# A change to a kernel

A Trainium2 kernel in Tile. Each change is traced through the code before it is run; then its result is given, and at the end why.

## The inputs

From the reference program:

~~~python
D_MODEL = 1024
BATCH = 1
SEQ = 512
DEPTH = 2
CTX_LEN = 256
GRID_W = 64
N_EVEN = (DEPTH + 1) // 2
N_ODD = DEPTH // 2
EPS = 1e-6
MLA_HEADS = 8
QK_NOPE = 64
QK_ROPE = 32
QK_HEAD = QK_NOPE + QK_ROPE
V_HEAD = 64
Q_LORA = 384
KV_LORA = 256
ROPE_BASE = 10000.0
Q_BLOCK = 128
FNET_GROUPS = 4
FNET_GROUP_W = 128
FNET_W = FNET_GROUPS * FNET_GROUP_W
CONF_GROUPS = 4
CONF_W = 512
CONF_WIDTH = 31
SC_W = 512
SC_WIDTH = 3
D_FF = -(-8 * D_MODEL // (3 * 256)) * 256
EVEN_KV_END = Q_LORA + KV_LORA + QK_ROPE
EVEN_IN = EVEN_KV_END + FNET_W
EVEN_MIX = MLA_HEADS * V_HEAD + FNET_W
ODD_IN = 2 * CONF_W + 3 * SC_W
ODD_MIX = CONF_W + SC_W
kernel_name = 'hybrid_mla_fnet_conformer_shortconv_dit'
_drawn_inputs = setup_inputs
def setup_inputs(seed: int = 0) -> dict:
    key = jax.random.key(seed)
    keys = iter(jax.random.split(key, 40))
    def normal(shape, scale):
        return jax.random.normal(next(keys), shape, jnp.float32) * scale
    def gain(shape):
        return 1.0 + 0.05 * jax.random.normal(next(keys), shape, jnp.float32)
    E, O, L, D = N_EVEN, N_ODD, DEPTH, D_MODEL
    return {
        'x': normal((BATCH, SEQ, D), 1.0),
        'c': normal((BATCH, D), 1.0),
        'ctx': normal((BATCH, CTX_LEN, D), 1.0),
        'c_ctx': normal((D,), 1.0),
        'ada_w': normal((L, D, 6 * D), 0.5 * D ** -0.5),
        'ada_b': normal((L, 6 * D), 0.02),
        'norm1_g': gain((L, D)),
        'norm2_g': gain((L, D)),
        'ffn_w1': normal((L, D, D_FF), D ** -0.5),
        'ffn_w3': normal((L, D, D_FF), D ** -0.5),
        'ffn_w2': normal((L, D_FF, D), D_FF ** -0.5),
        'a_w_in': normal((E, D, EVEN_IN), D ** -0.5),
        'a_q_ln_g': gain((E, Q_LORA)),
        'a_kv_ln_g': gain((E, KV_LORA)),
        'a_w_uq': normal((E, Q_LORA, MLA_HEADS, QK_HEAD), Q_LORA ** -0.5),
        'a_w_uk': normal((E, KV_LORA, MLA_HEADS, QK_NOPE), KV_LORA ** -0.5),
        'a_w_uv': normal((E, KV_LORA, MLA_HEADS, V_HEAD), KV_LORA ** -0.5),
        'a_q_norm_g': gain((E, QK_HEAD)),
        'a_k_norm_g': gain((E, QK_HEAD)),
        'a_w_out': normal((E, EVEN_MIX, D), EVEN_MIX ** -0.5),
        'b_w_in': normal((O, D, ODD_IN), D ** -0.5),
        'b_conf_dw': normal((O, CONF_WIDTH, CONF_W), CONF_WIDTH ** -0.5),
        'b_conf_dw_b': normal((O, CONF_W), 0.02),
        'b_conf_ln_g': gain((O, CONF_W)),
        'b_conf_ln_b': normal((O, CONF_W), 0.02),
        'b_sc_dw': normal((O, SC_WIDTH, SC_W), SC_WIDTH ** -0.5),
        'b_w_out': normal((O, ODD_MIX, D), ODD_MIX ** -0.5),
    }
def setup_inputs(seed=0):
    import zlib
    import numpy as np
    out = dict(_drawn_inputs(seed))
    spreads = {}
    factors = {'ctx': 7.054,
     'c_ctx': 2.785,
     'a_q_ln_g': 8.0,
     'a_kv_ln_g': 8.0,
     'a_w_uq': 3.09,
     'a_w_uk': 3.393,
     'a_q_norm_g': 8.0,
     'a_k_norm_g': 8.0,
     'b_conf_dw_b': 8.0,
     'b_conf_ln_g': 49.45,
     'b_conf_ln_b': 122.67,
     'norm2_g': 5.574}
    for name, (base, spread) in spreads.items():
        noise = np.random.default_rng([zlib.crc32(name.encode()), seed]).standard_normal(out[name].shape)
        drawn = base * np.exp(spread * noise) if base else spread * noise
        out[name] = jnp.asarray(drawn.astype(out[name].dtype))
    for name, factor in factors.items():
        out[name] = (out[name] * factor).astype(out[name].dtype)
    return out
~~~

## The kernel

This version passes the check below. Parts that the changes do not touch are left out, as marked.

~~~python
from contextlib import ExitStack
import numpy as np
import concourse.bass as bass
import concourse.tile as tile
from concourse import mybir
from concourse._compat import with_exitstack
F32 = mybir.dt.float32
F32R = mybir.dt.float32r
BF16 = mybir.dt.bfloat16
AF = mybir.ActivationFunctionType
ALU = mybir.AluOpType
AX = mybir.AxisListType
PSUM = bass.MemoryType.PSUM
P = 128
D = 1024
KT = 8
S = 512
HS = 256
CT = 256
NK = CT + S
NH = 8
DH = 96
FF = 22
EPS = 1e-6
NPIN = 1
WU = (2, 0, 8, 9)
DR, CQK = 7, (4, 6, 7)
# ... lines 28 to 33 stand in the diff
ODD_ORDER = "s0 s1 m0 s2 m1 v0 row tk tc tq"
END_ORDER = "p1 p2 O n0 O n1 n2 O O O"
OA = 4
MIX_ORDER = "G0 G3 G2 C0 G1 C2 C3 C1"
SA0, SA1, SC, PU, RB, TB, AB = 1, 20, 15, 6, 3, 5, 2
W2CHUNKS = ((0, 8), (8, 8), (16, 6))
# ... lines 40 to 46 stand in the diff
    ("ada_b", 96), ("norm1", 16), ("norm2", 16), ("qln", 3), ("kvln", 2), ("qg", 1), ("kg", 1),
    ("dw", 124), ("dwb", 4), ("lng", 4), ("lnb", 4), ("scdw", 12),
):
    _VEC[_n] = (_off, _w)
    _off += _w
NVEC = _off
@with_exitstack
def tile_dit(
    ctx: ExitStack, tc: tile.TileContext,
    xT, ctxT, cc, ada, vecs, rows, rope, ident_in, dft128, dft,
    w_in0, w_cq, w_uq, w_uk, w_uv, w_out0, w_in1, w_out1, w1, w3, w13, w2, out,
):
    nc = tc.nc
    V, A, G, T = nc.vector, nc.scalar, nc.gpsimd, nc.tensor
    const = ctx.enter_context(tc.tile_pool(name="const", bufs=1))
    units = ctx.enter_context(tc.tile_pool(name="units", bufs=3))
    big = ctx.enter_context(tc.tile_pool(name="big", bufs=1))
    tmp = ctx.enter_context(tc.tile_pool(name="tmp", bufs=4))
    sm = ctx.enter_context(tc.tile_pool(name="sm", bufs=4))
    pp = ctx.enter_context(tc.tile_pool(name="pp", bufs=8, space=PSUM))
    uid = [0]
    def nm(base):
        uid[0] += 1
        return f"{base}_{uid[0]}"
    def ps(shape=(P, S)):
        return pp.tile([P, S], F32, tag="ps", name=nm("ps"))
    def t2k(n=S):
        return tmp.tile([P, n], F32, tag="t", bufs=TB, name=nm("t"))
    def slot(i, shape, dt=F32):
        return big.tile(shape, dt, tag=f"S{i}", name=nm(f"s{i}"))
    def f32(ap):
        return ap.bitcast(F32)
    def split(hi, lo, src, eng=None):
        A.copy(hi, src)
        (eng or V).tensor_sub(lo, src, f32(hi))
    def hilo():
        return (units.tile([P, D], F32R, tag="whi", bufs=UB, name=nm("whi")),
                units.tile([P, D], F32R, tag="wlo", bufs=UB, name=nm("wlo")))
    def unit(src, n, lo_eng=None, parts=P):
        raw = units.tile([P, D], F32, tag="wraw", bufs=RB, name=nm("wraw"))
        hi, lo = hilo()
        nc.sync.dma_start(raw[:, :n], src)
        split(hi[:, :n], lo[:, :n], raw[:, :n], lo_eng)
        return hi, lo
    def raw_unit(src, n):
        raw = units.tile([P, D], F32, tag="wraw", bufs=RB, name=nm("wraw"))
        nc.sync.dma_start(raw[:, :n], src)
        return raw
# ... lines 95 to 106 left out
    scb = const.tile([P, D], F32, name="scb")
    crow = units.tile([P, D], F32, tag="ada", bufs=AB, name="crow")
    nc.sync.dma_start(crow[0:1, :], cc[0:1, :])
    A.activation(crow[0:1, :], crow[0:1, :], AF.Silu)
    X = [const.tile([P, S], F32, name=f"x{k}") for k in range(KT)]
    for k in range(KT):
# ... lines 113 to 120 left out
    def rsqrt_small(dst, src, n):
        G.tensor_tensor(dst, src, nhalf.to_broadcast([P, n]), ALU.pow)
    def ada_tile(dst, idx, src, scv, raw=None, pin=False):
        if raw is None:
            raw = units.tile([P, D], F32, tag="ada", bufs=AB, name=nm("ada"))
            nc.sync.dma_start(raw, src)
        i = V.tensor_tensor_reduce(raw, raw, scv, 1.0, vc("ada_b", idx), ALU.mult, ALU.add, accum_out=dst)
# ... lines 128 to 130 left out
        if c % 2 and (c < 16 or 24 <= c < 40):
            g = vc("norm1", l * 8 + c // 2) if c < 16 else vc("norm2", l * 8 + (c - 24) // 2)
            A.activation(dst, dst, AF.Identity, scale=g, bias=g)
    mods = {}
    def ada_jobs(l, key, base, n, pin=True):
        m = const.tile([P, n], F32, name=f"m_{l}_{key}")
        mods[l, key] = m
        return [lambda j=j: ada_tile(m[:, j:j + 1], l * 48 + base + j, ada[l * 48 + base + j], scb, pin=pin)
# ... lines 139 to 144 left out
    def pump(n):
        for _ in range(min(n, len(bg))):
            bg.pop(0)()
    def rstd_1(stat_mms, n, count):
        nt = n // P
        st = ps()
        for t in range(nt):
            stat_mms(st[:, 2 * t:2 * t + 2], t)
        ms = sm.tile([P, 4], F32, tag="ms", name=nm("ms"))
        V.tensor_scalar(ms[:, :nt], st[:, 0:2 * nt:2], 1.0 / count, EPS, ALU.mult, ALU.add)
        r = sm.tile([P, 4], F32, tag="r", name=nm("r"))
# ... lines 156 to 164 left out
    def rb_copy(b, n):
        rb = tmp.tile([P, HS], F32, tag="rb", bufs=2, name=nm("rb"))
        A.copy(rb[:, :n], b[:, :n])
        return rb
    def norm_tile(xk, rb, gp, sh, hi, lo, full=None):
        n = xk.shape[-1]
        t = t2k()
        V.scalar_tensor_tensor(t[:, :n], xk, gp, rb, ALU.mult, ALU.mult)
        if full is not None:
            A.activation(full, t[:, :n], AF.Identity, bias=sh)
            split(hi, lo, full)
            return
        A.activation(hi, t[:, :n], AF.Identity, bias=sh)
        V.scalar_tensor_tensor(lo, t[:, :n], sh, f32(hi), ALU.add, ALU.subtract)
# ... lines 179 to 183 left out
    HALF = ((0, HS), (HS, S))
    class Norm:
        def __init__(self, sq, m, full=None):
            self.sq, self.m, self.dg, self.h, self.full, self.fslots = sq, m, {}, None, None, full
        def s1(self, i):
            a, b = HALF[i]
            self.dg[i] = rstd_1(acc_stats(accs[self.sq][:, a:b]), HS, D)
        def s2(self, i):
            if self.h is None:
                self.h = alloc_h()
                if self.fslots is not None:
                    self.full = [slot(i, [P, 4, S]) for i in self.fslots]
            self.rb = rb_copy(rstd_2(self.dg[i], HS), HS)
            self.tiles(i, 0, NK2)
        def s3(self, i):
            self.tiles(i, NK2, KT)
        def tiles(self, i, k0, k1):
            hh, hl = self.h
            a, b = HALF[i]
            for k in range(k0, k1):
                full = None if self.full is None else self.full[k // 4][:, k % 4, a:b]
                norm_tile(X[k][:, a:b], self.rb, scale_col(self.m)(k), shift_col(self.m)(k), hh(k, a, b), hl(k, a, b), full)
    delayed = []
    def later(n, fn):
        delayed.append([n, fn])
# ... lines 209 to 217 left out
    def residual(m, psum, gcol, a, b, sq):
        V.scalar_tensor_tensor(X[m][:, a:b], psum, gcol, X[m][:, a:b], ALU.mult, ALU.add)
        if sq is None:
            return
        if m == 0:
            accs[sq] = tmp.tile([P, S], F32, tag="acc", bufs=1, name=nm("acc"))
# ... lines 224 to 232 left out
    def warm(n, src):
        for _ in range(n):
            T.matmul(wps[:, :P], ones, src[:, :P], start=True, stop=True)
    acc0 = tmp.tile([P, S], F32, tag="acc", bufs=1, name="acc0")
    for k in range(KT):
        q = acc0 if k == 0 else t2k()
        tc.keep_in_program_order(A.activation(q, X[k], AF.Square))
        if k > 0:
            warm(WU[0] if k < KT - 1 else WU[1], X[k])
            V.tensor_add(acc0, acc0, q)
    for i in range(2):
        tc.keep_in_program_order(A.copy(scb[:, i * S:(i + 1) * S], cps[i]))
# ... lines 245 to 247 left out
    wkr = slot("6a", [P, KT, 2, 32], F32R)
    sccb = slot("6b", [P, D])
# ... lines 250 to 254 left out
    for k in range(KT):
        apair = slot((11, 12, 13)[k % 3], [P, 2, D])
        for s in range(2):
            nc.sync.dma_start(apair[:, s, :], ada[2 * k + s])
        raw = units.tile([P, D], F32, tag="wraw", bufs=RB, name=nm("wraw"))
        nc.sync.dma_start(raw[:, :800], w_in0[k])
        parts = ((wkv[k // 4][:, k % 4], raw[:, :256]), (wkr[:, k], raw[:, 256:288]), (wfn[k // 2][:, k % 2], raw[:, 288:800]))
        def hi_parts():
            for d, r in parts:
                A.copy(d[:, 0, :], r)
        def lo_parts():
            for d, r in parts:
                (G if d is parts[1][0] else V).tensor_sub(d[:, 1, :], r, f32(d[:, 0, :]))
# ... lines 268 to 271 left out
        if k == 0:
            r0 = rstd_1(acc_stats(acc0), S, D)
# ... lines 274 to 278 left out
            fn_ps = [ps() for _ in range(4)]
# ... lines 280 to 283 left out
        if k in CQK:
            cqw[len(cqw)] = unit(w_cq[len(cqw)], D)
        if k == 0:
            lo_parts()
            rb0 = tmp.tile([P, S], F32, tag="acc", bufs=1, name="rb0")
            A.copy(rb0, b)
        st, sp = k == 0, k == KT - 1
        for i in range(2):
            mm3(kv_ps[i], wkvt(k, 0, i), wkvt(k, 1, i), h_hi(k), h_lo(k), st, sp)
        mm3(kr_ps[:32], wkvt(k, 0, 2), wkvt(k, 1, 2), h_hi(k), h_lo(k), st, sp)
        for i in range(4):
            c = slice(i * P, (i + 1) * P)
            mm3(fn_ps[i], wfn[k // 2][:, k % 2, 0, c], wfn[k // 2][:, k % 2, 1, c], h_hi(k), h_lo(k), st, sp)
    kr = const.tile([P, 6, 32], F32, name="kr")
    def kr_tok(p, t0, nt):
        kT = t2k()
        A.copy(kT[:32, :nt * P], p[:32, :nt * P])
        o = ps()
        def piece(t):
            T.transpose(o[:, t * 32:(t + 1) * 32], kT[:32, t * P:(t + 1) * P], ident[:32, :32])
            if t == nt - 1:
                V.tensor_copy(kr[:, t0:t0 + nt, :].rearrange("p t c -> p (t c)"), o[:, :nt * 32])
        return [lambda t=t: piece(t) for t in range(nt)]
    drips = []
    def drip(n=1):
        for _ in range(min(n, len(drips))):
            drips.pop(0)()
# ... lines 311 to 313 left out
    r_kv = sm.tile([P, 6], F32, tag="r_kv", bufs=1, name="r_kv")
    r_q = sm.tile([P, 4], F32, tag="r_q", bufs=1, name="r_q")
    def evac_lat(psums, n, hi, lo, gname, r_dst, count):
        sqt = []
        for i, p in enumerate(psums):
# ... lines 319 to 322 left out
            else:
                sqt.append(q)
            g = vc(gname, i)
            A.activation(hi[i], p[:, :n], AF.Identity, scale=g)
            if lo is None:
                continue
            V.scalar_tensor_tensor(lo[i], p[:, :n], g, f32(hi[i]), ALU.mult, ALU.subtract)
        nt = n // P
        st = ps()
        def piece(t, i):
            T.matmul(st[:, 2 * t:2 * t + 2], sqt[i][:, t * P:(t + 1) * P], ones[:, 0:2],
                     start=(i == 0), stop=(i == len(sqt) - 1))
            if t == nt - 1 and i == len(sqt) - 1:
                ms = sm.tile([P, 4], F32, tag="ms", name=nm("ms"))
                V.tensor_scalar(ms[:, :nt], st[:, 0:2 * nt:2], 1.0 / count, EPS, ALU.mult, ALU.add)
# ... lines 338 to 342 left out
    for i in range(4):
        A.copy(xf[:, i, :], fn_ps[i])
# ... lines 345 to 370 left out
    A.activation(sccb, sccb, AF.Silu)
    cx = slot(13, [P, KT, CT])
# ... lines 373 to 375 left out
    def ctx_ada(k, s):
        def f():
            if k == 2:
                ada_tile(cm[:, 2 * k + s:2 * k + s + 1], 2 * k + s, ada[2 * k + s], sccb, pin=True)
                return
            if s == 0:
                cst["a"] = slot((11, 12, None, 14, 2, 3, 2, 3)[k], [P, 2, D])
                nc.sync.dma_start(cst["a"], ada[2 * k:2 * k + 2].rearrange("s p d -> p s d"))
            ada_tile(cm[:, 2 * k + s:2 * k + s + 1], 2 * k + s, None, sccb, cst["a"][:, s, :], pin=True)
        return f
    def ctx_sq(k):
        def f():
            if k == 0:
                cst["acc"] = tmp.tile([P, S], F32, tag="acc", bufs=1, name="cacc")
# ... lines 390 to 395 left out
    def ctx_s1():
        cst["dg"] = rstd_1(acc_stats(cst["acc"][:, :CT]), CT, D)
    def ctx_s2():
        cst["rb"] = rb_copy(rstd_2(cst["dg"], CT), CT)
    def ctx_h(k):
        def f():
            if k == 0:
                cst["h"] = [slot(i, [P, KT, CT], F32R) for i in (2, 3)]
# ... lines 404 to 407 left out
    def cq_unit(i):
        def f():
            wh, wl = cqw.get(i) or unit(w_cq[i], D)
            p = ps()
            for k in range(KT):
                c = slice(k * P, (k + 1) * P)
                mm3(p, wh[:, c], wl[:, c], h_hi(k), h_lo(k), k == 0, k == KT - 1)
                if i > 0 or k > DR:
                    drip()
            cq_ps.append(p)
        return f
    ada_c = [ctx_ada(k, s) for k in range(KT) for s in range(2)]
    csq = [ctx_sq(k) for k in range(KT)]
    cjobs = csq[:4] + ada_c[:4] + csq[4:] + ada_c[4:8] + [ctx_s1] + ada_c[8:12] + [ctx_s2] + ada_c[12:]
    cjobs += [ctx_h(k) for k in range(KT)]
# ... lines 423 to 428 left out
    def out_proj(w_src, nk, hi, lo, gcol, sq, nxt=None):
        ust = {}
        pm = 8 // nk
        def step(m, a, b, k0=0, k1=nk):
            def f():
                if m // pm not in ust:
                    ust[m // pm] = unit(w_src[m // pm], D)
# ... lines 436 to 439 left out
                for k in range(k0, k1):
                    c = slice(((m % pm) * nk + k) * P, ((m % pm) * nk + k + 1) * P)
                    mm3(p, wh[:, c], wl[:, c], hi(k, a, b), lo(k, a, b), k == 0, k == nk - 1)
# ... lines 443 to 445 left out
        if nxt is None:
# ... lines 447 to 449 left out
        steps = early + [step(m, 0, S, nk - 1 if m < len(early) else 0) for m in range(h)] + [step(m, 0, HS) for m in range(h, 8)]
        tail = [step(m, HS, S) for m in range(h, 8)]
        tail.insert(a2, lambda: nxt.s2(0))
        tail.insert(a1, lambda: nxt.s1(0))
        return steps + tail + [lambda: nxt.s3(0)]
# ... lines 455 to 457 left out
    def f_load():
        fst["cs"] = slot(8, [P, 4, 512])
        nc.sync.dma_start(fst["cs"], dft)
        fst["d"] = tmp.tile([P, HS], F32, tag="rb", bufs=2, name="dft128")
        nc.sync.dma_start(fst["d"], dft128)
        fst["fa"] = slot(0, [P, 2, 4, 256])
    def f_a(g, tt):
        def f():
            for t in (tt, tt + 1):
                p = ps()
                T.matmul(p[:, :256], xf[:, g, t * P:(t + 1) * P], fst["d"], start=True, stop=True)
                A.copy(fst["fa"][:, g % 2, t, :], p[:, :256])
                drip()
        return f
    def f_b(g, s):
        def f():
# ... lines 474 to 482 left out
            A.copy(q[:, :255], p[:, c])
            y = t2k()
            A.copy(y[:, 0:257:256], pc[:, 0:257:256])
            V.tensor_sub(y[:, 1:256], pc[:, 1:256], q[:, :255])
            V.tensor_add(y[:, 257:512][:, ::-1], pc[:, 1:256], q[:, :255])
            split(yf_h[:, g, :], yf_l[:, g, :], y)
        return f
    fsteps = [f_load]
    for g in range(5):
        for s in range(2):
            if g < 4:
                fsteps.append(f_a(g, 2 * s))
            if g > 0:
                fsteps.append(f_b(g - 1, s))
# ... lines 497 to 499 left out
    def kr_prep(t0, nt):
        def f():
            ksq = t2k()
            n = nt * 32
            src = kr[:, t0:t0 + nt, :]
            V.tensor_mul(ksq[:, :n].rearrange("p (t c) -> p t c", c=32), src, src)
            V.reduce_sum(krs[:, t0:t0 + nt], ksq[:, :n].rearrange("p (t c) -> p t c", c=32), axis=AX.X)
            V.tensor_scalar(krs[:, t0:t0 + nt], krs[:, t0:t0 + nt], DH * EPS, None, ALU.add)
            if t0 == 0:
# ... lines 509 to 522 left out
    def k_load():
        kst["uk"] = unit(w_uk, D)
    def v_load():
        kst["uv"] = unit(w_uv, D)
# ... lines 527 to 530 left out
    def kv_a(t):
        def f():
# ... lines 533 to 540 left out
            A.activation(q, kp, AF.Square, scale=rc)
            ss = sm.tile([P, NH], F32, tag="ss", name=nm("ss"))
            V.reduce_sum(ss, q.rearrange("p (h c) -> p h c", c=64), axis=AX.X)
            V.tensor_scalar(ss, ss, krs[:, t:t + 1], 1.0 / DH, ALU.add, ALU.mult)
            rh = sm.tile([P, NH], F32, tag="rh", name=nm("rh"))
# ... lines 546 to 548 left out
    def kv_v(t):
        def f():
# ... lines 551 to 557 left out
            A.activation(vh[t], vp.rearrange("p (h c) -> p h c", c=64), AF.Identity, scale=rc)
        return f
    def kv_b(t):
        def f():
            kp, rh = kst[t]
            rs = sm.tile([P, NH], F32, tag="rs", name=nm("rs"))
            V.tensor_scalar(rs, rh, r_kv[:, t:t + 1], None, ALU.mult)
            if ktok[t // 2] is None:
# ... lines 566 to 573 left out
    def q_load():
        u = slot(1, [P, 2, 768])
        nc.sync.dma_start(u, w_uq[0:2].rearrange("i p c -> p i c"))
        kst["uq"] = [u[:, 0, :], u[:, 1, :], raw_unit(w_uq[2], 768)]
    def q_a(t):
        def f():
            uq = kst["uq"]
            tc_ = slice(t * P, (t + 1) * P)
            ss = sm.tile([P, NH], F32, tag="ss", name=nm("ss"))
            qps = []
            for hf in range(2):
# ... lines 585 to 588 left out
                qps.append(p)
                q = t2k()
                A.activation(q[:, :384], p[:, :384], AF.Square, scale=r_q[:, t:t + 1])
                V.reduce_sum(ss[:, hf * 4:hf * 4 + 4], q[:, :384].rearrange("p (h c) -> p h c", c=DH), axis=AX.X)
            V.tensor_scalar(ss, ss, 1.0 / DH, EPS, ALU.mult, ALU.add)
            rh = sm.tile([P, NH], F32, tag="rh", name=nm("rh"))
# ... lines 595 to 597 left out
    def q_b(t):
        def f():
            qps, rh = kst["q", t]
            rs = sm.tile([P, NH], F32, tag="rs", name=nm("rs"))
            V.tensor_scalar(rs, rh, r_q[:, t:t + 1], None, ALU.mult)
            if qtok[t // 2] is None:
# ... lines 604 to 619 left out
    def ctx_proj():
# ... lines 621 to 623 left out
        for i in range(2):
            for k in range(KT):
                mm3(kvc_ps[i][:, :CT], wkvt(k, 0, i), wkvt(k, 1, i),
                    hc_h[:, k, :], hc_l[:, k, :], k == 0, k == KT - 1)
        for k in range(KT):
            mm3(krc_ps[:32, :CT], wkvt(k, 0, 2), wkvt(k, 1, 2), hc_h[:, k, :], hc_l[:, k, :], k == 0, k == KT - 1)
# ... lines 630 to 641 left out
    A.copy(identr, ident)
    def a_alloc():
        for i in (2, 13):
            kt = slot(i, [P, 2048], F32R)
            kTt.append(kt[:, :2 * NK].rearrange("p (s c) -> p s c", s=2))
            if i == 2:
                ost["nmx"] = kt[:, 2 * NK:2 * NK + 388].rearrange("p (t c) -> p t c", t=4)
                G.memset(f32(ost["nmx"]), 0.0)
            G.memset(f32(kTt[-1][96:97, 0, :]), 1.0)
        ost["qT"] = slot(14, [P, 2, 2, S], F32R)
        p5 = slot(5, [P, 2, D])
        ost["pb"] = [None, p5[:, 0], None, p5[:, 1], None, slot("6b", [P, D])]
    ost = {}
    def tr_evac(dst, o, n, p, g):
        A.activation(dst[0:96, 0, o:o + n], p[:96, :n], AF.Identity, scale=g)
        V.scalar_tensor_tensor(dst[0:96, 1, o:o + n], p[:96, :n], g, f32(dst[0:96, 0, o:o + n]),
                               ALU.mult, ALU.subtract)
# ... lines 659 to 675 left out
    def a_max(h, tp):
        def f():
            kT, qT = kTt[h % 2], ost["qT"][:, h % 2]
            if tp == 0:
                ost["mx", h] = sm.tile([P, 8], F32, tag="mx", name=nm("mx"))
# ... lines 681 to 690 left out
            if tp == 1:
                V.tensor_max(mx[:, 0:4], mx[:, 0:4], mx[:, 4:8])
                V.tensor_scalar(ost["nmx"][:, :, 96], mx[:, 0:4], -1.0, None, ALU.mult)
        return f
    def a_row(h):
        def f():
# ... lines 697 to 700 left out
            A.copy(qT[96:97, 0, :], p[96:97, :])
        return f
    def a_score(h, tp):
        def f():
            kT, qT = kTt[h % 2], ost["qT"][:, h % 2]
            raw = ost["pb"][(3 * h + tp) % 6]
            if raw is None:
                raw = units.tile([P, D], F32, tag="wraw", bufs=RB, name=nm("praw"))
            for s in range(2):
# ... lines 710 to 715 left out
                A.activation(raw[:, s * S:(s + 1) * S], p, AF.Exp, scale=float(DH) ** -0.5)
            ost["p", h, tp] = raw
        return f
    def a_av(j, tp):
        def f():
# ... lines 721 to 733 left out
            if tp == 2:
                ost["sr", j] = t2k()
                A.copy(ost["sr", j], su)
                ost["or"] = t2k()
                A.copy(ost["or"], p)
        return f
    def a_nrm(j, i):
        def f():
            if i == 0:
                st = ps()
                for t in range(4):
                    T.matmul(st[:, 2 * t:2 * t + 2], ost["sr", j][:, t * P:(t + 1) * P], sel, start=True, stop=True)
                r = sm.tile([P, 8], F32, tag="rs", name=nm("rs"))
                V.reciprocal(r, st[:, 0:8])
                ost["r"] = r
            elif i == 1:
# ... lines 750 to 754 left out
            else:
                if j % 2 == 0:
                    o_t.append(slot((9, 10)[j // 2], [P, 2, 2, S], F32R))
                d = o_t[j // 2][:, j % 2]
                V.tensor_mul(ost["or"], ost["or"], ost["rb"])
                split(d[:, 0, :], d[:, 1, :], ost["or"])
# ... lines 761 to 767 left out
    for h in range(NH):
        made = {f"s{i}": a_score(h, i) for i in range(3)}
        if h + 1 < NH:
            made.update(m0=a_max(h + 1, 0), m1=a_max(h + 1, 1), row=a_row(h + 1))
        if h + 2 < NH:
            made.update(tq=a_trq(h + 2), tk=a_trk(h + 2, 2, 4), tc=a_trk(h + 2, 0, 2))
        j = h // 2
        made.update({f"v{i}": a_av(j, i) for i in range(3)})
        if j > 0:
            made.update({f"p{i}": a_av(j - 1, i) for i in range(3)})
            made.update({f"n{i}": a_nrm(j - 1, i) for i in range(3)})
        asteps += [made[x] for x in (EVEN_ORDER, ODD_ORDER)[h % 2].split() if x in made]
    g1s = ada_jobs(0, "g1", 16, 8)
    s2s = ada_jobs(0, "s2", 24, 16)
    weave(pre, (g1s + s2s)[:SA0])
    weave(asteps, (g1s + s2s)[SA0:SA1])
    n2_0 = Norm("n2_0", mods[0, "s2"])
    def mix(i):
        def f(k, a, b):
# ... lines 787 to 793 stand in the diff
            raw = raw_unit(src, D)
            u = slot(i, [P, 2, D], F32R)
            split(u[:, 0, :], u[:, 1, :], raw)
            head.append((u[:, 0, :], u[:, 1, :]))
        return head
    oout = out_proj(w_out0, 8, mix(0), mix(1), mods[0, "g1"], "n2_0", n2_0)
    end = {f"p{i}": a_av(NH // 2 - 1, i) for i in range(3)}
    end.update({f"n{i}": a_nrm(NH // 2 - 1, i) for i in range(3)})
    last, pos = [], 0
    for x in END_ORDER.split():
        if x == "O":
            last.append(oout[pos])
            pos += 1
        else:
            last.append(end[x])
    weave(last, (g1s + s2s)[SA1:])
    head0 = head_units(0)
    for f in oout[pos:]:
        f()
    def proj(srcs, nrm, done, first=3, lo_eng=None, head=(), mid=None):
        hh, hl = nrm.h
        n = len(srcs)
        head = list(head)
        head += [unit(s, D, lo_eng) for s in srcs[len(head):first]]
        pss = [ps() for _ in range(first)]
        def mm(u, k, a, b):
            c = slice(k * P, (k + 1) * P)
            wh, wl = head[u]
            mm3(pss[u][:, a:b], wh[:, c], wl[:, c], hh(k, a, b), hl(k, a, b), k == 0, k == KT - 1)
        for k in range(KT):
            for u in range(first):
                mm(u, k, 0, HS)
            if k == PH[0]:
                nrm.s1(1)
# ... lines 828 to 841 stand in the diff
                mm3(p, wh[:, c], wl[:, c], hh(k), hl(k), k == 0, k == KT - 1)
            done(i, p)
    def ffn(l, nrm, head, sq_next=None, make_next=None):
        gt = {}
        held = {}
        def done(i, p):
            f = i // 2
            if i % 2 == 0:
                s = t2k()
                A.activation(s, p, AF.Silu)
                held[f] = s
                return
            g = t2k()
            V.tensor_mul(g, p, held.pop(f))
            if f in (4, 5):
                gt[f] = slot(("6a", "6b")[f % 2], [P, 2, S], F32R)
            elif f % 2 == 0:
                d = slot(4 + f // 2, [P, 2, 2, S], F32R)
                gt[f], gt[f + 1] = d[:, 0], d[:, 1]
            split(gt[f][:, 0, :], gt[f][:, 1, :], g)
            pump(2)
        proj(ffn_srcs(l), nrm, done, NF, head=head)
        g2 = mods[l, "g2"]
        for mt in range(KT):
            chunks = [unit(w2[l, mt, :, a:a + n, :], n * P) for a, n in W2CHUNKS]
            p = ps()
            nxt = None
            if mt == KT - 1 and make_next is not None:
                pump(len(bg))
                nxt = make_next()
            for hf, (a, b) in enumerate(((0, S),) if mt < KT - 1 else HALF):
                for ci, ((wh, wl), (k0, n)) in enumerate(zip(chunks, W2CHUNKS)):
                    for kk in range(n):
                        f = k0 + kk
                        c = slice(kk * P, (kk + 1) * P)
                        mm3(p[:, a:b], wh[:, c], wl[:, c], gt[f][:, 0, a:b], gt[f][:, 1, a:b], f == 0, f == FF - 1)
                        if nxt is not None and hf == 1 and f in FH:
                            (nxt.s1, nxt.s2)[FH.index(f)](0)
                residual(mt, p[:, a:b], g2[:, mt:mt + 1], a, b, sq_next)
                if sq_next is None:
                    nc.sync.dma_start(out[mt, :, a:b], X[mt][:, a:b])
            pump(2)
# ... lines 884 to 900 stand in the diff
            f = i // 2
            if i % 2 == 0:
                s = t2k()
                A.activation(s, p, AF.Silu)
                held[f] = s
                return
            g = t2k()
# ... lines 908 to 913 stand in the diff
            V.tensor_sub(lo4[:, :, a], lo4[:, :, a], lo4[:, :, b])
# ... lines 915 to 1025 stand in the diff
    bg.extend(ada_jobs(1, "s2", 24, 16))
    bg.extend(ada_jobs(1, "g2", 40, 8))
    n1_1 = ffn(0, n2_0, head0, "n1_1",
               lambda: Norm("n1_1", mods[1, "s1"]))
    cbuf = slot(12, [P, 2, 1028])
    sc_h = slot(13, [P, 4, S], F32R)
    sc_l = slot(14, [P, 4, S], F32R)
    cf = {}
    st1 = {}
    cq_ = []
    gq_ = []
    def cpump(n):
        for i in range(n):
            if not cq_:
                return
            q = cq_[i % min(2, len(cq_))]
            q.pop(0)()
            if not q:
                cq_.remove(q)
    def gpump(n):
        for _ in range(min(n, len(gq_))):
            gq_.pop(0)[1]()
    def conv_jobs(j, cp):
# ... lines 1049 to 1054 left out
        def first():
            A.activation(acc, cp[:, 0:S], AF.Identity, scale=vec[:, o:o + 1], bias=vc("dwb", j))
        def tap(dst, src, w):
            V.scalar_tensor_tensor(dst, cp[:, w:w + S], vec[:, o + w:o + w + 1], src, ALU.mult, ALU.add)
        def gtap(w):
            d = part if w == nd else cbuf[:, w % 2, 516:516 + S]
            A.activation(d, cp[:, w:w + S], AF.Identity, scale=vec[:, o + w:o + w + 1])
            if w > nd:
                G.tensor_add(part, part, d)
# ... lines 1064 to 1070 left out
        jobs = [first]
        for w in range(1, nd):
            jobs.append(lambda w=w: tap(st1["acc", j] if w == 30 else acc, acc, w))
        if ng:
            jobs.append(merge)
        jobs.append(lambda: later(2, lambda: ln(j)))
        return jobs
    def ln(j):
# ... lines 1079 to 1081 left out
        V.scalar_tensor_tensor(acc, p, -1.0 / P, acc, ALU.mult, ALU.add)
        q = t2k()
        A.activation(q, acc, AF.Square)
        def s1():
            dg = rstd_1(acc_stats(q), S, P)
            later(1, lambda: s2(dg))
        def s2(dg):
            V.tensor_mul(acc, acc, rstd_2(dg, S))
            y = t2k()
            A.activation(y, acc, AF.Silu, scale=vc("lng", j), bias=vc("lnb", j))
            cf[j] = slot((4, 5, "6a", 7)[j], [P, 2, S], F32R)
            split(cf[j][:, 0, :], cf[j][:, 1, :], y)
        later(1, s1)
    order = [(x, int(g[1])) for g in MIX_ORDER.split() for x in ("ga" if g[0] == "G" else "cxb")]
    uidx = {"a": 0, "g": 4, "b": 8, "c": 12, "x": 16}
    def done1(i, p):
# ... lines 1098 to 1102 left out
        elif kind == "a":
            cp = slot((4, 5, "6a", 7)[j], [P, 542])
            G.memset(cp[:, 0:15], 0.0)
            G.memset(cp[:, 527:542], 0.0)
            V.tensor_mul(cp[:, 15:527], p, st1["g"])
            cq_.append(conv_jobs(j, cp))
        elif kind == "c":
            s = t2k()
            A.copy(s, p)
            st1["c"] = s
        elif kind == "x":
            u = cbuf[:, 0, 0:514]
            G.memset(u[:, 0:1], 0.0)
            G.memset(u[:, 513:514], 0.0)
            V.tensor_mul(u[:, 1:513], p, st1["c"])
            o = _VEC["scdw"][0] + 3 * j
            y = t2k()
            A.activation(y, u[:, 0:512], AF.Identity, scale=vec[:, o:o + 1])
            V.scalar_tensor_tensor(y, u[:, 1:513], vec[:, o + 1:o + 2], y, ALU.mult, ALU.add)
            V.scalar_tensor_tensor(y, u[:, 2:514], vec[:, o + 2:o + 3], y, ALU.mult, ALU.add)
            st1["y"] = y
        else:
            y = t2k()
            V.tensor_mul(y, p, st1["y"])
            split(sc_h[:, j, :], sc_l[:, j, :], y)
        cpump(PU)
        gpump(GU)
        tick()
    proj([w_in1[uidx[k] + j] for k, j in order], n1_1, done1, lo_eng=G)
    g1b = mods[1, "g1"]
    for f in out_proj(w_out1[1], 4, lambda k, a, b: sc_h[:, k, a:b], lambda k, a, b: sc_l[:, k, a:b], g1b, None):
        f()
        cpump(PU)
        gpump(GU)
# ... lines 1137 to 1147 stand in the diff
    ang = np.concatenate([(t // 64).astype(np.float32)[:, None] * inv, (t % 64).astype(np.float32)[:, None] * inv], -1)
    rope = np.concatenate([np.cos(ang), np.sin(ang)], -1).astype(np.float32)
    rope = rope.reshape(4, P, 32).transpose(1, 0, 2)
    i = np.arange(P)
    a = 2 * np.pi * np.outer(i, i) / P
    d128 = (np.concatenate([np.cos(a), np.sin(a)], 1) / np.sqrt(P)).astype(np.float32)
    a = 2 * np.pi * (np.outer(np.arange(S), np.arange(257)) % S) / S
    dft = (np.concatenate([np.cos(a), np.sin(a[:, 1:256])], 1) / np.sqrt(S)).astype(np.float32)
    return rope, d128, dft.reshape(4, P, 512).transpose(1, 0, 2), np.eye(P, dtype=np.float32)
def _unit_cols(w, m):
    k, n = w.shape
    return w.reshape(k // P, P, n // m, m).transpose(2, 1, 0, 3).reshape(n // m, P, (k // P) * m)
def kernel(**inputs):
    import concourse.bacc as _bacc
    from concourse.bass_utils import run_bass_kernel_spmd as _run
    v = {k: np.asarray(a) for k, a in inputs.items()}
    def cols(a):
        return a.reshape(-1, P).T
# ... lines 1166 to 1170 left out
    ada = v["ada_w"].reshape(2, D, 48, P).transpose(0, 2, 3, 1)[:, ordr].reshape(96, P, D)
# ... lines 1172 to 1183 left out
    def out_units(w):
        return w.reshape(2, 4, P, 4, 2, P).transpose(0, 3, 2, 4, 1, 5).reshape(2, 4, P, D)
    w1, w3 = (np.stack([_unit_cols(v[k][l], P) for l in range(2)]) for k in ("ffn_w1", "ffn_w3"))
    arrays = {
# ... lines 1188 to 1190 left out
        "ada": ada,
# ... lines 1192 to 1202 left out
        "w1": w1, "w3": w3,
        "w13": np.concatenate([w3[1:, NPL:, :, 512:], w1[1:, NPL:], w3[1:, NPL:, :, :512]], 3),
        "w2": np.stack([_unit_cols(v["ffn_w2"][l], P).reshape(8, P, FF, P) for l in range(2)]),
# ... lines 1206 to 1208 left out
    for name, a in arrays.items():
        a = np.ascontiguousarray(a)
        feed[f"in_{name}"] = a
        args.append(nc.dram_tensor(f"in_{name}", a.shape, mybir.dt.from_np(a.dtype), kind="ExternalInput").ap())
    args.append(nc.dram_tensor("out_0", (8, P, S), F32, kind="ExternalOutput").ap())
# ... lines 1214 to 1217 left out
    return np.ascontiguousarray(got.reshape(D, S).T)[None]
~~~

## The check

Each version is built for the chip and then run in the instruction-level simulator with its race detector on. The run must end, and the outputs must be finite and agree with the reference within bounds. A version can fail by a data race, a semaphore race, a deadlock, NaN or inf, wrong values, a read of memory that it has not written, or a refusal by the build. The simulator fills memory that was never written with NaN and refuses most reads of bytes that still belong to an earlier tile. Tile gives a tile its slot at its first write; tiles of one tag take their slots in the order in which the code first writes them, while other ready work may be reordered; a deadlock over slots is found when the kernel is built. The race detector takes semaphore waits and drains, with what follows from them, as order. Queue order serves between TensorE's matmuls and transposes, except in the row-tile case below; on another engine it does not order a compute instruction's write after an earlier compute instruction's read, whatever the distance. It also counts as data races, when nothing orders them, two engines on one PSUM bank and 32-partition quadrant, reads included; two matmuls from different row tiles of one tiling mode into one bank and quadrant; and two Pool instructions in which different Q7 cores both read or both write the same 16 partitions, the cores being counted from each operand's start partition. A wait on an engine's compute instruction covers its earlier compute instructions. Most reads of SBUF or PSUM bytes last written under another tensor's name are refused, padding included.

## Change 1, to the kernel above

~~~diff
--- before.py
+++ after.py
@@ -28,6 +28,7 @@
 GT, GU = (3, 4, 7, 5), 4
 OH = {8: (5, 1, 2), 4: (2, 1, 2)}
 FH = (5, 14)
+TS = 3
 PH = (2, 3)
 HU, NF, NK2 = (14, 13, 8), 5, 5
 EVEN_ORDER = "m0 p1 p2 s0 m1 s1 s2 n0 tk row n1 n2 tq tc"
@@ -40,7 +41,7 @@
 SEGS = ((0, 8), (8, 7), (15, 7))
 NPL = 3
 UB = 5
-SL = (1,)
+BLK = {1: tuple(range(NPL, FF))}
 _VEC = {}
 _off = 0
 for _n, _w in (
@@ -787,7 +788,7 @@
             return (yf_h, yf_l)[i][:, k, a:b] if k < 4 else o_t[(k - 4) // 2][:, k % 2, i, a:b]
         return f
     def ffn_srcs(l):
-        return [w[l, f] for f in range(NPL if l in SL else FF) for w in (w1, w3)]
+        return [w[l, f] for f in range(NPL if l in BLK else FF) for w in (w1, w3)]
     def head_units(l):
         head = []
         for i, src in zip(HU, ffn_srcs(l)):
@@ -828,14 +829,14 @@
             if k == PH[1]:
                 nrm.s2(1)
                 nrm.s3(1)
-        if mid is not None:
-            mid()
         for u in range(first):
             for k in range(KT):
                 mm(u, k, HS, S)
             done(u, pss[u])
         for i in range(first, n):
             wh, wl = unit(srcs[i], D, lo_eng)
+            if i == n - 1 and mid is not None:
+                mid()
             p = ps()
             for k in range(KT):
                 c = slice(k * P, (k + 1) * P)
@@ -884,17 +885,25 @@
         if nxt is not None:
             nxt.s3(0)
         return nxt
-    TSL = (11, 12, 5, 7)
-    GSL = (4, 6, 13, 14)
-    def ffn_strassen(l, nrm, head):
+    TSL = ((9, 10, 11, 12), (11, 12, 5, 7))
+    GSL = ((4, 6, 5, 7), (4, 6, 13, 14))
+    RSL = ((13, 14), (8, 9))
+    def ffn_blocks(l, nrm, head, sq_next=None, make_next=None):
         gt, held, st = {}, {}, {}
         left, right = (0, HS), (HS, S)
+        blk = BLK[l]
+        def wblk(f):
+            return w13[l - 1, f - NPL]
+        def sum_tile(i):
+            if i % 3 == 0:
+                return slot(10, [P, D])
+            return units.tile([P, D], F32, tag="ada", bufs=AB, name=nm("s13"))
         def gslot(f):
             i = next(f - a for a, n in SEGS if a <= f < a + n)
-            if GSL[i // 2] == 6:
+            if GSL[l][i // 2] == 6:
                 gt[f] = slot(("6a", "6b")[i % 2], [P, 2, S], F32R)
             elif i % 2 == 0:
-                d = slot(GSL[i // 2], [P, 2, 2, S], F32R)
+                d = slot(GSL[l][i // 2], [P, 2, 2, S], F32R)
                 gt[f], gt[f + 1] = d[:, 0], d[:, 1]
             return gt[f]
         def done(i, p):
@@ -908,6 +917,7 @@
             V.tensor_mul(g, p, held.pop(f))
             d = gslot(f)
             split(d[:, 0, :], d[:, 1, :], g)
+            pump(2)
         def forms():
             lo4, hi4 = nrm.full
             a, b = slice(0, HS), slice(HS, S)
@@ -915,111 +925,195 @@
             V.tensor_sub(lo4[:, :, b], hi4[:, :, b], lo4[:, :, b])
             V.tensor_add(hi4[:, :, b], hi4[:, :, b], lo4[:, :, a])
             V.tensor_sub(hi4[:, :, a], hi4[:, :, b], hi4[:, :, a])
-            th = [slot(i, [P, 4, S], F32R) for i in TSL[:2]]
-            tl = [slot(i, [P, 4, S], F32R) for i in TSL[2:]]
-            for x, c in ((0, a), (0, b), (1, b), (1, a)):
+            th = [slot(i, [P, 4, S], F32R) for i in TSL[l][:2]]
+            tl = [slot(i, [P, 4, S], F32R) for i in TSL[l][2:]]
+            for x, c in ((1, b), (0, a), (0, b), (1, a)):
                 split(th[x][:, :, c], tl[x][:, :, c], nrm.full[x][:, :, c])
             def t_op(x, half):
                 return lambda kk: (th[x][:, kk, half[0]:half[1]], tl[x][:, kk, half[0]:half[1]])
             st["T1"], st["T3"], st["T4"], st["T2"] = t_op(0, left), t_op(0, right), t_op(1, left), t_op(1, right)
-        raws = {}
-        def load(f):
-            if f >= FF:
-                return
-            w = w13[l - SL[0], f - NPL]
-            raw = slot(RSL[f % 3], [P, 3, S])
-            nc.sync.dma_start(raw, w[:, :3 * S].rearrange("p (q c) -> p q c", q=3))
-            s13 = units.tile([P, D], F32, tag="ada", bufs=AB, name=nm("s13"))
-            for q in range(2):
-                nc.sync.dma_start(s13[:, q * S:(q + 1) * S], w[:, 3 * S:])
-            G.dma_start(s13, w[:, :D], accum_op=ALU.add)
-            raws[f] = raw, s13, w
-        RSL = (8, 9, 10)
-        wf = {}
+        raws, sums, wf = {}, {}, {}
         def view(u, o):
             return lambda kk: tuple(x[:, o + kk * P:o + (kk + 1) * P] for x in u)
-        def prep1(f):
-            raw, s13, w = raws[f]
+        def load_raw(i):
+            if i < len(blk):
+                raws[blk[i]] = raw = slot(RSL[l][i % 2], [P, 3, S])
+                nc.sync.dma_start(raw, wblk(blk[i])[:, :3 * S].rearrange("p (q c) -> p q c", q=3))
+        def load_sums(i):
+            if i < len(blk):
+                w = wblk(blk[i])
+                sums[blk[i]] = s13 = sum_tile(i)
+                for q in range(2):
+                    nc.sync.dma_start(s13[:, q * S:(q + 1) * S], w[:, 3 * S:])
+                G.dma_start(s13, w[:, :D], accum_op=ALU.add)
+        def prep_block(f):
+            w = wf[f] = {}
+            raw, s13 = raws[f], sums[f]
             a22, a11, a12 = (raw[:, q, :] for q in range(3))
-            ua, u13 = hilo(), hilo()
-            split(*ua, raw[:, 1:3, :].rearrange("p q c -> p (q c)"))
-            split(*u13, s13)
-            s24 = units.tile([P, D], F32, tag="wraw", bufs=RB, name=nm("s24"))
-            V.tensor_add(s24[:, :S], s13[:, :S], a11)
-            V.tensor_add(s24[:, S:], a12, s24[:, :S])
-            wf[f] = {"a11": view(ua, 0), "a12": view(ua, S), "s1": view(u13, 0), "s3": view(u13, S), "s24": s24}
-        def prep2(f):
-            raw, _, _ = raws.pop(f)
-            u24 = hilo()
-            u22 = units.tile([P, 2, S], F32R, tag="wraw", bufs=RB, name=nm("u22"))
-            split(*u24, wf[f].pop("s24"))
-            split(u22[:, 0, :], u22[:, 1, :], raw[:, 0, :])
-            wf[f].update({"s2": view(u24, 0), "s4": view(u24, S), "a22": view((u22[:, 0, :], u22[:, 1, :]), 0)})
+            def pair(u, x, y):
+                w[x], w[y] = view(u, 0), view(u, S)
+            def a():
+                w["ua"] = ua = hilo()
+                A.copy(ua[0], raw[:, 1:3, :].rearrange("p q c -> p (q c)"))
+            def b():
+                w["s24"] = units.tile([P, D], F32, tag="wraw", bufs=RB, name=nm("s24"))
+                V.tensor_add(w["s24"][:, :S], s13[:, :S], a11)
+            def c():
+                V.tensor_add(w["s24"][:, S:], a12, w["s24"][:, :S])
+            def d():
+                ua = w.pop("ua")
+                V.tensor_sub(ua[1], raw[:, 1:3, :].rearrange("p q c -> p (q c)"), f32(ua[0]))
+                pair(ua, "a11", "a12")
+            def e():
+                u = hilo()
+                split(*u, w.pop("s24"))
+                pair(u, "s2", "s4")
+            def g():
+                u = hilo()
+                split(*u, s13)
+                pair(u, "s1", "s3")
+            def h():
+                u = units.tile([P, 2, S], F32R, tag="wraw", bufs=RB, name=nm("u22"))
+                split(u[:, 0, :], u[:, 1, :], a22)
+                w["a22"] = view((u[:, 0, :], u[:, 1, :]), 0)
+            return [a, b, c, d, e, g, h]
+        def two_units(dst, srcs, n):
+            keep = []
+            def load():
+                for x in srcs:
+                    r = raw_unit(x, n)
+                    keep.append([r])
+            def hi(i):
+                keep[i] += hilo()
+                r, h_, l_ = keep[i]
+                A.copy(h_[:, :n], r[:, :n])
+            def lo(i):
+                r, h_, l_ = keep[i]
+                V.tensor_sub(l_[:, :n], r[:, :n], f32(h_[:, :n]))
+                dst.append((h_, l_))
+            def none():
+                pass
+            return load, [none, none, none, none, lambda: (hi(0), lo(0)), lambda: (hi(1), lo(1)), none]
         def prod(o, wv, bv, start=True):
             for kk in range(4):
                 wh, wl = wv(kk)
                 bh, bl = bv(kk)
                 for i, (w, b) in enumerate(((wh, bh), (wh, bl), (wl, bh))):
                     T.matmul(o, w, b, start=start and kk == 0 and i == 0, stop=kk == 3 and i == 2, skip_group_check=True)
-        def job(f, nf):
+        def nothing():
+            pass
+        def block_window(f, tail, prep, after):
             w = wf.pop(f)
             hh, hl = nrm.h
             def h_op(x, half):
                 return lambda kk: (hh(4 * x + kk, *half), hl(4 * x + kk, *half))
-            load(f + 2)
             b1, b2, b3 = ps(), ps(), ps()
-            m6, c11, m7, m4, m5 = b1[:, :HS], b1[:, HS:], b2[:, :HS], b2[:, HS:], b3[:, :HS]
+            c11, m6, m7, m5 = b1[:, :HS], b2[:, :HS], b2[:, HS:], b3[:, :HS]
             q, c = t2k(), t2k()
+            tail[0]()
+            prep[1]()
+            tail[1]()
+            prod(c11, w["a11"], h_op(0, left))
+            A.copy(q[:, HS:], c11)
+            prep[2]()
+            tail[2]()
+            prod(m6, w["s2"], st["T2"])
+            V.tensor_sub(q[:, :HS], q[:, HS:], m6)
+            prep[3]()
+            prep[4]()
             prod(m5, w["s1"], st["T1"])
             prod(m7, w["s3"], st["T3"])
-            prod(m6, w["s2"], st["T2"])
-            prod(c11, w["a11"], h_op(0, left))
-            A.copy(q[:, HS:], c11)
-            if nf < FF:
-                prep1(nf)
-            V.tensor_sub(q[:, :HS], q[:, HS:], m6)
             V.tensor_add(c[:, HS:], q[:, :HS], m7)
             V.tensor_add(c[:, :HS], c[:, HS:], m5)
-            prod(m4, w["a22"], st["T4"])
+            prep[5]()
+            prod(m6, w["a22"], st["T4"])
+            V.tensor_add(c[:, HS:], c[:, HS:], m6)
+            prep[6]()
             prod(c11, w["a12"], h_op(1, left), False)
+            A.activation(q[:, HS:], c11, AF.Silu)
+            after()
             prod(m5, w["s4"], h_op(1, right), False)
-            if nf < FF:
-                prep2(nf)
-            V.tensor_add(c[:, HS:], c[:, HS:], m4)
-            A.activation(q[:, HS:], c11, AF.Silu)
-            V.tensor_add(q[:, :HS], q[:, :HS], m5)
-            A.activation(q[:, :HS], q[:, :HS], AF.Silu)
-            V.tensor_mul(c, c, q)
-            d = gslot(f)
-            for o, i in ((0, HS), (HS, 0)):
-                A.activation(d[:, 0, o:o + HS], c[:, i:i + HS], AF.Identity, scale=-1.0)
-                V.scalar_tensor_tensor(d[:, 1, o:o + HS], c[:, i:i + HS], -1.0, f32(d[:, 0, o:o + HS]), ALU.mult, ALU.subtract)
+            def t0():
+                V.tensor_add(q[:, :HS], q[:, :HS], m5)
+                A.activation(q[:, :HS], q[:, :HS], AF.Silu)
+            def t1():
+                V.tensor_mul(c, c, q)
+            def t2():
+                d = gslot(f)
+                for o, i in ((HS, 0), (0, HS)):
+                    A.activation(d[:, 0, o:o + HS], c[:, i:i + HS], AF.Identity, scale=-1.0)
+                    V.scalar_tensor_tensor(d[:, 1, o:o + HS], c[:, i:i + HS], -1.0, f32(d[:, 0, o:o + HS]), ALU.mult, ALU.subtract)
+            return [t0, t1, t2]
+        def run_prep(p, k0=0):
+            for x in p[k0:]:
+                x()
         def mid():
             forms()
-            load(NPL)
-            load(NPL + 1)
-            prep1(NPL)
-            prep2(NPL)
+            for i in range(3):
+                load_sums(i)
+            for i in range(2):
+                load_raw(i)
+            run_prep(prep_block(blk[0]))
         proj(ffn_srcs(l), nrm, done, NF, head=head, mid=mid)
         g2 = mods[l, "g2"]
+        ctx2 = tc.manual_schedule()
+        ctx2.__enter__()
+        tail = [nothing] * 3
+        ready = {blk[0]: True}
         for a, n in SEGS:
-            for f in range(max(a, NPL), a + n):
-                job(f, f + 1)
-            wu = {}
+            last = a + n == FF
+            first = max(a, NPL)
+            wu = []
+            def w2src(mt):
+                return w2[l, mt, :, a:a + n, :]
+            nxt_prep = None
+            for f in range(first, a + n):
+                i = blk.index(f)
+                load_sums(i + 3)
+                load_raw(i + 2)
+                if f == a + n - 1:
+                    prep = wprep
+                else:
+                    prep = nxt_prep or prep_block(f + 1)
+                    if nxt_prep is None:
+                        prep[0]()
+                nxt_prep = None
+                after = nothing
+                if f + 2 < a + n:
+                    nxt_prep = prep_block(f + 2)
+                    after = nxt_prep[0]
+                elif f + 2 == a + n:
+                    wload, wprep = two_units(wu, [w2src(0), w2src(1)], n * P)
+                    after = wload
+                tail = block_window(f, tail, prep, after)
+            raw2 = [raw_unit(w2src(2), n * P)]
             def down(mt, c0, c1, p):
-                if mt not in wu:
-                    wu[mt] = unit(w2[l, mt, :, a:a + n, :], n * P)
                 wh, wl = wu[mt]
                 for kk in range(n):
                     c = slice(kk * P, (kk + 1) * P)
                     mm3(p[:, c0:c1], wh[:, c], wl[:, c], gt[a + kk][:, 0, c0:c1], gt[a + kk][:, 1, c0:c1], kk == 0, kk == n - 1)
                 residual(mt, p[:, c0:c1], g2[:, mt:mt + 1], c0, c1, None)
-                if a + n == FF:
+                if last:
                     nc.sync.dma_start(out[mt, :, c0:c1], X[mt][:, c0:c1])
+            for x in tail:
+                x()
+            tail = [nothing] * 3
             for mt in range(KT):
+                if mt + 3 < KT:
+                    raw2.append(raw_unit(w2src(mt + 3), n * P))
+                if mt + 2 < KT:
+                    u = hilo()
+                    split(u[0][:, :n * P], u[1][:, :n * P], raw2.pop(0)[:, :n * P])
+                    wu.append(u)
+                if not last and mt == KT - 3:
+                    pn = prep_block(a + n)
+                    run_prep(pn[:4])
+                if not last and mt == KT - 2:
+                    run_prep(pn[4:])
                 p = ps()
-                for c0, c1 in HALF if a + n == FF and mt == KT - 1 else ((0, S),):
+                for c0, c1 in HALF if last and mt == KT - 1 else ((0, S),):
                     down(mt, c0, c1, p)
+        ctx2.__exit__(None, None, None)
     bg.extend(ada_jobs(0, "g2", 40, 8))
     bg.extend(ada_jobs(1, "s1", 0, 16))
     bg.extend(ada_jobs(1, "g1", 16, 8))
@@ -1137,11 +1231,11 @@
         tick()
     cpump(200)
     flush()
-    n2_1 = Norm("n2_1", mods[1, "s2"], (9, 10))
+    n2_1 = Norm("n2_1", mods[1, "s2"], (13, 14))
     head1 = head_units(1)
     for f in out_proj(w_out1[0], 4, lambda k, a, b: cf[k][:, 0, a:b], lambda k, a, b: cf[k][:, 1, a:b], g1b, "n2_1", n2_1):
         f()
-    ffn_strassen(1, n2_1, head1)
+    ffn_blocks(1, n2_1, head1)
 def _consts():
     t = np.arange(S)
     inv = (np.float32(10000.0) ** (-np.arange(8, dtype=np.float32) / np.float32(8))).astype(np.float32)
~~~

### Trace

1. Hunks in order.
   - Constants: `TS = 3` is added; `SL = (1,)` becomes `BLK = {1: tuple(range(NPL, FF))}`, the blocks 3..21. `HU, NF, NK2 = (14, 13, 8), 5, 5` is an unchanged context line.
   - `ffn_srcs`: tests `l in BLK`; six sources for l=1, as before.
   - `proj`: `mid()` moves to the last unit, i = n-1 = 5, after its `unit` load.
   - `ffn_blocks`: slot tables are indexed by layer. For l=1: T operands S11, S12, S5, S7; gates S4, 6a/6b, S13, S14; raws S8, S9. Sum tiles use S10 or tag "ada".
   - `done` gains `pump(2)`; the order in `forms` changes.
   - Block prep is cut into seven closures; windows use PSUM `b1`, `b2`, `b3`; a manual schedule surrounds the block loop; w2 units are prefetched.
   - End: `Norm("n2_1", ..., (9, 10))` becomes `(13, 14)`; the call is renamed.

2. PSUM in `block_window`. Would an opening matmul of one product clear the has_written bits of an unfinished sum? The views are `c11, m6, m7, m5 = b1[:, :HS], b2[:, :HS], b2[:, HS:], b3[:, :HS]`. `c11` and `m5` resume with `start=False`. The Trainium skill (PSUM) says that a first matmul clears bits over the whole 2 KiB bank in the quadrants it writes, without touching data. `c11` is alone in `b1` and `m5` alone in `b3`, so nothing clears their bits between the two products. `m6` and `m7` share `b2`, but each is a complete product and never resumed; a start by one leaves the other's data. The second `m6` product (a22) comes after `V.tensor_sub(q[:, :HS], q[:, HS:], m6)` in code, a tracked write after read. Sound.

3. Tag "whi"/"wlo", `UB = 5`. For f=4: on entry `ua(4)`, `u24(4)`, `u13(4)` and `ua(5)` are live. `prep[4]` adds `u24(5)`: five. `prep[5]` adds `u13(5)`, after `prod(m5, w["s1"], ...)` and `prod(m7, w["s3"], ...)` are the last reads of `u13(4)`: five again. `after()` allocates `ua(6)`, by then `ua(4)` has had its last read in the `c11` a12 product. At the segment end, f=7, `wprep` takes two with `ua`, `u24`, `u13` live: five. The count fits.

4. Tag "wraw", `RB = 3`. At f=6, `prep[6]` writes `u22(7)` once `u22(6)` has been read; `s24(7)` was popped and split in `e`. `wload` then adds two raws: three. `raw_unit(w2src(2), ...)` follows window 7, in which `u22(7)` and both raws get their last reads. That fits as well.

5. Blocks' data. For i=0, `sum_tile(0)` is S10; i=1 and 2 take the two "ada" buffers (`AB = 2`); i=3 is S10 again, loaded in window f=3, where block 3's sum tile has already been read by `prep_block(3)` in `mid`. `load_raw(2)` in that window reuses S8, whose block-3 raw also has all its reads in `mid`. The two sync loads into halves of `s13` precede the accumulating Pool DMA in code, and Tile orders the overlap through its semaphores. `q` and `c` are written by `A.copy`, the `tensor_sub` and the adds before their reads: `q[:, HS:]`, then `q[:, :HS]`, then `c`.

6. The moved norm slots. Question: who else holds S13 and S14 when `n2_1` first writes its full tiles? The end of the program reads `n2_1 = Norm("n2_1", mods[1, "s2"], (13, 14))`, then `head1 = head_units(1)`, then the `out_proj(w_out1[0], ...)` loop. `head_units` runs `for i, src in zip(HU, ffn_srcs(l))` with `u = slot(i, [P, 2, D], F32R)`, with `HU = (14, 13, 8)`. So at trip 0 head[0] is written in S14, at trip 1 head[1] in S13, at trip 2 head[2] in S8. The pool `big` has `bufs=1`, so each tag S13 and S14 has one slot. Earlier tenants `sc_h` (S13) and `sc_l` (S14) are last read by `out_proj(w_out1[1], ...)`, code before this point, so the head units can get in.

7. The full tiles come next in code. `out_proj` inserts `lambda: nxt.s2(0)` in its tail; `s2` does `self.full = [slot(i, [P, 4, S]) for i in self.fslots]` and `tiles(0, 0, 5)`. For k=0..3 the first write is `A.activation(full, t[:, :n], AF.Identity, bias=sh)` into `full[0]`, S13; k=4 writes `full[1]`, S14. These are second in each tag's order, behind the head units, and need the head tiles released.

8. When is head[1] (S13) released? Its readers are in `proj`: `mm(u, 0, 0, HS)` for u=1 and on through `mm(u, k, HS, S)`. The first reads `hh(0, 0, HS)`. For a norm with full tiles, that operand is written only by `split(hi, lo, full)` in `norm_tile`, following the activation into `full[0]` and then returning. Hence the activation into S13 waits for head[1]'s release; that waits for the matmul of head[1]; the matmul waits for `hh(0, 0, HS)`; that waits for the same activation. The S14 pair makes the same loop through head[0] and `full[1]` at k=4.

9. Could a reordering break it? First writes of one tag follow code order, and `head_units(1)` precedes the whole loop, so full cannot go first. Could it hold in the earlier arrangement too? There the full tiles were S9 and S10, tags that `HU` does not name; the head units were alone in S13 and S14, with the gate tiles entering only after `proj`'s reads. Could layer 0 be affected? Its `Norm("n2_0", ...)` passes no full slots. The cycle thus comes from the last hunk alone, and every line in it is printed, save the two accessor bodies of `nrm.h`, which only select columns of the norm's output.

10. Remaining places. `pump(2)` in the new `done` runs background jobs, if any are left. `TS` is not read by a printed line. `mid` at i=5 comes after the first-half and second-half reads of head[2] in S8, so `load_raw(0)` into S8 is consistent. The lines of `alloc_h` are left out; nothing here turns on its slots.

11. Weighing: the prefetch counts and banks hold on paper, while the S13/S14 tag order closes a loop between slot release and the norm output on any schedule. It should be met when the schedule is built, before any number is computed. The forecast is a deadlock over slots.

Verdict before the run: it deadlocks (chance of passing: 3 in 100).

### Result

The version deadlocked.

~~~text
DeadlockException: Deadlock detected!
Tile s8_1194_7237 (needed by I-7238, InstDMACopy from kernel.py::941) is waiting for a slot of tag 'S8' of pool 'big' (bufs=1); all of that tag's slots are held by s8_1100_6563.
Tile s10_1207_7291 (needed by I-7292, InstDMACopy from kernel.py::947) is waiting for a slot of tag 'S10' of pool 'big' (bufs=1); all of that tag's slots are held by s10_1191_7225.
Tile s13_1138_6768 (needed by I-6777, InstActivation from kernel.py::175) is waiting for a slot of tag 'S13' of pool 'big' (bufs=1); all of that tag's slots are held by s13_1098_6558.
Tile s14_1139_6769 (needed by I-6797, InstActivation from kernel.py::175) is waiting for a slot of tag 'S14' of pool 'big' (bufs=1); all of that tag's slots are held by s14_1096_6553.
Tile t_1147_6813 (needed by I-6814, InstActivation from kernel.py::228) is waiting for a slot of tag 't' of pool 'tmp' (bufs=5); all of that tag's slots are held by t_1142_6775, t_1143_6780, t_1144_6785, t_1145_6790, t_1146_6795.
If the tiles on a line above must be live at the same time, raise bufs= for their tag or give some of them another tag.
  line 1308, in kernel: with tile.TileContext(nc) as tc:
~~~

## Trying a fix

Step 8 found this: s13_1138 and s14_1139 are the full tiles written at line 175, and s13_1098 and s14_1096 are the head units holding S13 and S14. The `Norm` line set it off; the full tiles need slots outside `HU`. S9 and S10 serve, released in `forms`.

~~~diff
--- before.py
+++ after.py
@@ -1232,5 +1232,5 @@
     cpump(200)
     flush()
-    n2_1 = Norm("n2_1", mods[1, "s2"], (13, 14))
+    n2_1 = Norm("n2_1", mods[1, "s2"], (9, 10))
     head1 = head_units(1)
     for f in out_proj(w_out1[0], 4, lambda k, a, b: cf[k][:, 0, a:b], lambda k, a, b: cf[k][:, 1, a:b], g1b, "n2_1", n2_1):
~~~

The full tiles no longer queue behind head units. In `mid`, `forms` reads S9 and S10 for the last time before `load_sums(0)` takes S10 and `load_raw(1)` takes S9, so no new loop arises and no space is added. Recounted, the block windows peak at five weight pairs and three "wraw" tiles. The remaining risk is a fault hidden so far, in the manual schedule or the moved prefetches. Chance of passing: 88 in 100.

The patched version passed the check.

The pass confirms that moving the norm's full tiles out of S13 and S14 cures the fault; the patched version was not run on a chip. It gives up the move of those tiles: `load_sums(0)` and `load_raw(1)`, which reuse S10 and S9, now have to wait for the reads of the full tiles in `forms`. The block windows, prefetches and manual schedule stay.

## Why change 1 failed

The deciding rule is the stated one that tiles of one tag are first written in code order, together with `bufs=1` for the pool `big` in the code. A later tile must then not be one that the earlier tile's last reader needs.

Before the change, the full tiles had the pair `(9, 10)`, which `HU` does not name. The same head units in S14, S13 and S8 could therefore wait for their matmuls without holding up the norm.

On a chip. The build stops while the instructions are being ordered, so no program exists and nothing reaches a chip.

The trace in hindsight. The forecast of a deadlock was right, and steps 6 to 8 decided it.

One count in step 3 is too high. At f=7, `wprep` starts with three `hilo` pairs live, and its second pair comes after the last read of `u13`, so the peak there is four, not five. The peak of five at f=4 holds, and so do the three `wraw` tiles of step 4. Step 9 says that every line of the loop is printed save two accessor bodies, which is too strong, because the body of `mm3` is left out as well.

Steps 2 to 5 and 10 named no second fault. The patched version keeps those banks, windows, sum tiles and prefetches as the change wrote them, and it passed, so the check found no fault in them.

To carry over. When a change moves a tile to another tag of a `bufs=1` pool, list every tile of that tag first written earlier in the code, and check that its last reader does not depend on the moved tile. Then check in the same way that the moved tile's last reader does not depend on a tile of that tag first written later.
